# A change to a kernel

A Trainium2 kernel in raw Bass. Each change is traced through the code before it is run; then its result is given, and at the end why.

## The inputs

From the reference program:

~~~python
D_MODEL = 1024
BATCH = 1
SEQ = 512
DEPTH = 1
EPS = 1e-6
D_FF = 4 * D_MODEL
M_HEADS = 4
M_DV = D_MODEL // 8
M_DQK = M_DV // 2
M_CONV = 5
M_CHUNK = 128
A_HEADS = 4
A_NOPE = D_MODEL // 8
A_ROPE = D_MODEL // 16
A_DV = D_MODEL // 8
A_DH = A_NOPE + A_ROPE
Q_LORA = D_MODEL // 4
KV_LORA = D_MODEL // 8
ROPE_THETA = 10000.0
Q_BLOCK = 128
M_QK_W = M_HEADS * M_DQK
M_V_W = M_HEADS * M_DV
N_GATES = 4 * M_HEADS
D_MIX = M_HEADS * M_DV + A_HEADS * A_DV
IN_WIDTHS = (M_QK_W, M_QK_W, M_V_W, M_V_W, N_GATES, Q_LORA, KV_LORA, A_ROPE)
D_IN = M_QK_W * 2 + M_V_W * 2 + N_GATES + Q_LORA + KV_LORA + A_ROPE
ATTN_HEADS = 4
QK_DIM = 64
V_DIM = 2 * QK_DIM
ATTN_WIDTH = ATTN_HEADS * V_DIM
ROPE_DIM = QK_DIM // 4
ROPE_THETA_2 = 500000.0
HYENA_WIDTH = D_MODEL // 2
HYENA_ORDER = 2
FILTER_BANDS = 16
FILTER_EMB = 2 * FILTER_BANDS + 1
FILTER_HIDDEN = 64
DECAY_TARGET = 1e-2
FAST_DECAY_PCT = 0.3
SLOW_DECAY_PCT = 1.5
Q_COLS = ATTN_HEADS * 2 * QK_DIM
V_COLS = ATTN_WIDTH
def setup_inputs(seed=0):
    out = dict(first_inputs(seed))
    for name, value in second_inputs(seed + 1).items():
        if name != "x":
            out[name + "_2"] = value
    return out
def setup_inputs(seed=0):
    import zlib
    import numpy as np
    out = dict(_drawn_inputs(seed))
    spreads = {}
    factors = {'g_mix_norm': 3.462,
     'conv_b': 24.017,
     'g_mlstm_out': 5.836,
     'g_cq': 8.0,
     'g_ckv': 8.0,
     'g_q': 8.0,
     'g_k': 8.0,
     'g_ffn_norm': 2.9,
     'norm1_g_2': 6.399,
     'short_conv_b_2': 8.0,
     'q_norm_g_2': 8.0,
     'k_norm_g_2': 23.219,
     'lambda_q1_2': 42.627,
     'lambda_k1_2': 23.628,
     'lambda_q2_2': 7.674,
     'lambda_k2_2': 200.0,
     'subln_g_2': 200.0,
     'filt_b1_2': 8.0,
     'filt_b2_2': 8.0,
     'filt_b3_2': 8.0,
     'filt_freq_2': 8.0,
     'norm2_g_2': 15.886}
    for name, (base, spread) in spreads.items():
        noise = np.random.default_rng([zlib.crc32(name.encode()), seed]).standard_normal(out[name].shape)
        drawn = base * np.exp(spread * noise) if base else spread * noise
        out[name] = __import__('jax').numpy.asarray(drawn.astype(out[name].dtype))
    for name, factor in factors.items():
        out[name] = (out[name] * factor).astype(out[name].dtype)
    return out
~~~

## The kernel

This version passes the check below. Parts that the changes do not touch are left out, as marked.

~~~python
import collections
import itertools
from contextlib import ExitStack
import numpy as np
import concourse.bass as bass
from concourse import mybir
from concourse.alu_op_type import AluOpType as ALU
F = mybir.dt.float32
R = mybir.dt.float32r
I32 = mybir.dt.int32
ACT = mybir.ActivationFunctionType
AX = mybir.AxisListType.X
P = 128
# ... lines 14 to 29 left out
class Line:
    def __init__(self, e, name, sems, at, final):
        self.e, self.name, self.sems, self.at, self.final = e, name, sems, at, final
        self.n, self.passed = 0, {}
    def step(self, *key):
        self.n += 1
        if key:
            self.at[key] = (self.name, self.n)
        return self.sems[self.name], 1
    def also(self, *key):
        self.at[key] = (self.name, self.n)
    def wait_ge(self, *key):
        if not self.final and key not in self.at:
            return
        name, v = self.at[key]
        if v > self.passed.get(name, 0):
            self.e.wait_ge(self.sems[name], v)
            self.passed[name] = v
# ... lines 48 to 52 left out
        self.at[what, self.name] = (self.name, self.n)
# ... lines 54 to 63 left out
        self.src, self.shape, self.lo = src, shape, lo
        self.slot = self.high = self.before = self.high_before = self.high_after = None
def col_tiles(w, c0, nt, lo="gg"):
# ... lines 67 to 77 left out
class Weights:
    def __init__(self, I):
# ... lines 80 to 94 left out
        self.gt = [[col_tiles(W2, 3072 + o + jp * 256, 2) for o in (0, 1024)] for jp in range(4)]
        self.br = [[branch_tile(I[k][0], 2 * jp) for k in ("w_branch_attn_2", "w_branch_hyena_2")] for jp in range(4)]
# ... lines 97 to 102 left out
        for jp in range(4):
            t += self.gt[jp][0] + self.gt[jp][1] + self.br[jp]
# ... lines 105 to 114 left out
        self.place()
    def place(self):
        held = [self.filt[0], self.fout[0], self.tabF[0], self.tabI[0]]
        freed = [x for x in self.all if x not in held]
        freed.insert(freed.index(self.ff2[1][1][-1]) + 1, held[0])
        i = freed.index(self.qkv2[0][1]) + 1
        freed[i:i] = held[1:]
        slots, highs = [(s, None) for s in range(3)], [(h, None) for h in range(2)]
        split = [x for x in freed if x.lo]
        queue = split[:]
        for x in (x for x in self.all if x.lo):
            while not highs:
                y = queue.pop(0)
                highs.append((y.high, y))
                if y is self.o[1]:
                    highs.append((2, None))
            x.high, x.high_before = highs.pop(0)
            if x.high_before:
                x.high_after = ("used", x.high_before.n)
            elif x.high == 2:
                self.opened, x.high_after = x, ("mm", "bo", 15)
        last = split[-NB:]
        for x in self.all:
            while not slots:
                y = freed.pop(0)
                used = ("used", y.n)
                slots.append((y.slot, used))
                if y is self.o[1]:
                    slots += [(s, ("mm", "qT", 3, 1)) for s in range(3, NS)]
                if y in last:
                    slots.append((NS + y.high, used))
                if y is self.out2[1][1]:
                    slots += [(NS + NB, used), (NS + NB + 1, used), (NS + NB + 3, used)]
                if y is self.router[0]:
                    slots.append((NS + NB + 2, ("router rows",)))
            x.slot, x.before = slots.pop(0)
    def follow(self, x):
        return [y for y in self.all if y.high_before is x]
def program(nc, I, out, at, final):
    ctx = ExitStack()
    with ctx:
# ... lines 156 to 165 left out
        st = sb("st", [P, 512])
# ... lines 167 to 169 left out
        def place(off, n, shape=None, dt=F):
            assert off + n <= LW, (off + n, LW)
            v = nc.alloc_sbuf_tensor_at(f"m{next(names)}", [P, n], dt, offset=base + 4 * off)[:, :]
            return v if shape is None else view(v, *shape)
        top = [0]
        def A(n, shape=None, dt=F):
            o = top[0]
            top[0] += (n + 7) // 8 * 8
            return place(o, n, shape, dt)
# ... lines 179 to 195 left out
        slot_x = [place(o, CHUNK) for o in slot_at]
        slot_lo = [place(o, CHUNK, dt=R) for o in slot_at[:NS]]
        slot_hi = [place(o, CHUNK, dt=R) for o in high_at]
# ... lines 199 to 201 left out
        for x in w.all:
            x.raw = cut(slot_x[x.slot], x.shape)
            if x.lo:
                x.h, x.l = cut(slot_hi[x.high], x.shape), cut(slot_lo[x.slot], x.shape)
        def half(x, q):
            m = x.shape[1] // 2
            return slice(q * m, (q + 1) * m)
# ... lines 209 to 222 left out
        xn1 = place(mark_b1, 4096, (4, 1024))
# ... lines 224 to 229 left out
        rb = (slice(0, 4), slice(32, 36))
# ... lines 231 to 240 left out
        Q = place(3 * CHUNK, 3072, (4, 4, 192))
        KK = place(3 * CHUNK + 3072, 3072, (4, 4, 192))
        VV = place((NS + 2) * CHUNK, 2048, (4, 512))
# ... lines 244 to 246 left out
        QT = place(mark_b1, 2048, (4, 512))
        KT = place(mark_b1 + 2048, 2048, (4, 512))
        QR = place(mark_b1 + 4096, 1024, (2, 512))
        KR = kt.rearrange("p a b -> p (a b)").rearrange("p (a b) -> p a b", a=2)
        five = [place(mark_u + 512 * i, 512) for i in range(5)]
# ... lines 252 to 259 left out
        yh = (place(num0, 4096, (8, 512), R), place(mark_b1 + 5144, 4096, (8, 512), R))
        xn2 = place(mark_b1, 4096, (4, 1024))
# ... lines 262 to 265 left out
        rl = [A(512), place(hid0 + 1024, 512), place(hid0 + 1536, 512)]
        hid = [place(hid0, 512), place(hid0 + 512, 512)]
        tmpS = place(hid0 + 1024, 1024)
        fw = w.filt[0].raw
        xn3 = place(BASE + 4096, 4096, (4, 1024))
        top[0] = BASE
        u3 = (A(4096, (8, 512), R), A(4096, (8, 512), R))
        mark_b2 = top[0] + 2048
# ... lines 274 to 284 left out
        top[0] = mark_b2
        A(2048)
        QK2 = A(4096, (2, 4, 512))
        V2 = A(2048, (4, 512))
        EEb = A(3072)
        tmpQ = EEb[:, 0:2048]
        qkT2 = A(4096, (2, 4, 512))
        EE = [EEb[:, 512 * k:512 * k + 512] for k in range(6)]
        AT = [A(512), A(512)]
# ... lines 294 to 302 stand in the diff
        top[0] = BASE + 4096
        uh = A(4096, (4, 1024), R)
        ul = A(4096, (4, 1024), R)
        assert top[0] == mark_e
        A(1024)
        ulF = place(BASE + 8192, 4096, (4, 1024))
        u4 = (A(4096, (8, 512), R), A(4096, (8, 512), R))
        AF0, PO0 = A(64, (4, 16)), A(64, (4, 16))
        AR, WR, MK = (place(BASE + 512 * i, 512) for i in range(3))
# ... lines 312 to 321 left out
        XI = place(BASE, 2048, (8, 4, 64))
        GU = A(1024, (2, 512))
        assert top[0] <= LW8 - 3 * CHUNK
        def line(e, name):
            return Line(e, name, sems, at, final)
        def sync(e):
            s = line(e, "sp")
            for i in range(4):
                e.dma_start(X[:, i, :], I["x"][0, i * P:(i + 1) * P, :]).then_inc(sems[f"in_x{i}"], 16)
                at["x", i] = (f"in_x{i}", 16)
            e.dma_start(small[:, P:NSMALL], I["small"][:, P:NSMALL]).then_inc(sems["in_small"], 16)
            at["small",] = ("in_small", 16)
            loads = collections.Counter()
            for x in w.all:
                if x is w.out2[1][0]:
                    s.wait_ge("used", w.br[3][1].n)
                    e.dma_start(n2r, I["n2row"]).then_inc(sems["in_n2"], 16)
                    at["n2r",] = ("in_n2", 16)
                if x.before == ("router rows",):
                    s.wait_ge("used", w.router[0].n)
# ... lines 342 to 346 left out
                at["w", x.n] = (f"slot{x.slot}", loads[x.slot])
# ... lines 348 to 352 left out
        ps = {}
        def tensor(e):
            p = line(e, "pe")
            holder, turn = [None] * 8, collections.Counter()
            def take(*key, of=tuple(range(8))):
                b = of[turn[of] % len(of)]
                turn[of] += 1
                if holder[b]:
                    p.wait_ge("ev", *holder[b])
                holder[b] = key
                ps[key] = banks[b]
                return banks[b]
            def three(o, lh, ll, rh, rl, first, last):
                e.matmul(o, lh, rh, start=first, stop=False)
                e.matmul(o, ll, rh, start=False, stop=False)
                return e.matmul(o, lh, rl, start=False, stop=last)
# ... lines 369 to 383 left out
            def ft_tile(key, x, j0, u, N, fresh=False):
                m = x.shape[2] // P
                bs = [take(*key, j0 + j) for j in range(m)]
                for q in range(2):
                    p.wait_ge("lo", x.n, q)
                    ks = range(4 * q, 4 * q + 4)
                    for j, k in [(j, k) for k in ks for j in range(m)] if fresh else [(j, k) for j in range(m) for k in ks]:
                        p.wait_ge("u", N, k)
                        c = slice(j * P, (j + 1) * P)
                        r = three(bs[j][:, :], x.h[:, k, c], x.l[:, k, c], u[0][:, k, :], u[1][:, k, :], k == 0, k == 7)
                        if k == ks[-1]:
                            r.then_inc(*p.step("mm", *key, j0 + j, q))
                p.also("used", x.n)
            def tf_part(x, s, q, i, b, n, u, nk):
                c = slice(i * P, (i + 1) * P)
                for k in range(2 * q, 2 * q + 2):
                    r = three(b[:, 0:n], u[0][:, s + k, c], u[1][:, s + k, c], x.h[:, k, :], x.l[:, k, :],
                              s + k == 0, s + k == nk - 1)
                return r
            def tf_tile(key, x, s, n, u, nk, ready):
# ... lines 404 to 408 left out
                if s + 4 < nk:
                    for q in range(2):
                        p.wait_ge("lo", x.n, q)
                        for i in range(4):
                            tf_part(x, s, q, i, bs[i], n, u, nk).then_inc(*p.step())
                else:
                    p.wait_ge("lo", x.n, 0)
                    p.wait_ge("lo", x.n, 1)
# ... lines 417 to 419 left out
                p.also("used", x.n)
# ... lines 421 to 431 left out
            x, b = w.wg[0], take("gates")
            for k in range(8):
                p.wait_ge("lo", x.n, k // 4)
                p.wait_ge("u", "gmix", k)
                r = three(b[:, :], x.h[:, k, :], x.l[:, k, :], u1[0][:, k, :], u1[1][:, k, :], k == 0, k == 7)
            r.then_inc(*p.step("mm", "gates"))
            p.also("used", x.n)
            tf(("ck",), w.ck, 448, u1, all_u("gmix"))
            for j, x in enumerate(w.qk):
                ft_tile(("qk",), x, 2 * j, u1, "gmix")
# ... lines 442 to 458 left out
            p.also("used", vu.n)
# ... lines 460 to 466 left out
            p.also("used", vk.n)
# ... lines 468 to 483 left out
            def decays(h):
# ... lines 485 to 487 left out
                for c in range(4):
                    s = slice(c * P, (c + 1) * P)
# ... lines 490 to 524 left out
            for d in range(2):
                decays(d)
                rest = tuple(b for b in range(8) if holder[b][:2] not in (("qkm", d), ("D", d)))
                for hp in range(2):
                    for n in range(3):
                        c = n if d == 0 else 3 - n
                        b = take("st", d, hp, n, of=rest)
# ... lines 532 to 542 left out
            six, two = tuple(range(6)), (6, 7)
            def turn_head(h, name):
# ... lines 545 to 550 left out
                b = take(name, h, 0, of=six)
                flip4(b, lambda i: src[:, i, h, 0:128]).then_inc(*p.step("mm", name, h, 0))
                b = take(name, h, 1, of=six)
# ... lines 554 to 556 left out
            for s in range(21):
                if s < 16:
# ... lines 559 to 562 left out
                    b = take("s", s, of=six)
# ... lines 564 to 569 left out
                if 0 <= s - 3 < 16:
                    n = s - 3
                    b = take("pt", n, of=six)
                    p.wait_ge("pn", n)
                    flip4(b, lambda k: PP[n % 3][:, k * P:(k + 1) * P]).then_inc(*p.step("mm", "pt", n))
                if s >= 5:
                    n = s - 5
                    h, i = n // 4, n % 4
                    b = ps["bo", h] if i else take("bo", h, of=two)
# ... lines 579 to 585 left out
                if 14 <= s < 18:
                    h = s - 14
                    b = take("yt", h, of=six)
# ... lines 589 to 607 left out
            for hb in range(2):
                for j, x in enumerate(w.ff1[hb]):
                    ft_tile(("ff1", hb), x, 2 * j, u2, "gffn", fresh=hb == 0 and j == 0)
# ... lines 611 to 615 left out
            p.also("used", w.filt[0].n)
            p.mark("ffn")
            norm_turn("n1", xn3)
# ... lines 619 to 638 left out
            for j, x in enumerate(w.hy):
                ft_tile(("hy",), x, 2 * j, u3, "n1", fresh=j == 0)
                for i in ((0,), (1, 2), (3,), ())[j]:
                    filter_mm(0, i)
            for od in range(2):
# ... lines 644 to 660 left out
                if od == 0:
                    ft_tile(("hy",), w.hy2[0], 8, u3, "n1")
                else:
                    tf(("q2",), w.qkv2[0], 512, u3, all_u("n1"))
                p.wait_ge("w", w.tabI[0].n)
                for c in range(4):
                    b = take("iv", od, c)
                    p.wait_ge("fd", od, 1, c // 2)
                    cs = slice(c * P, (c + 1) * P)
# ... lines 670 to 678 left out
                if od == 0:
                    for i in range(4):
                        filter_mm(1, i)
                    ft_tile(("hy",), w.hy2[1], 10, u3, "n1")
            for x in (w.fout[0], w.tabF[0], w.tabI[0]):
                p.also("used", x.n)
            p.mark("hyena")
            tf(("k2",), w.qkv2[1], 512, u3, all_u("n1"))
            tf(("v2",), w.qkv2[2], 512, u3, all_u("n1"))
            for x in range(2):
                for h in range(4):
                    b = take("qk2", x, h)
# ... lines 691 to 709 stand in the diff
                    n = s - 5
                    h, i = n // 4, n % 4
                    b = ps["bo2", h] if i else take("bo2", h, of=two)
                    p.wait_ge("ev", "at", n)
                    if n == 0:
                        for k in range(4):
                            p.wait_ge("ev", "v2", k)
                    for k in range(4):
# ... lines 718 to 725 stand in the diff
                p.wait_ge("O4n")
                flip4(b, lambda q: O4[:, h, q * P:(q + 1) * P]).then_inc(*p.step("mm", "ot", h))
            p.mark("ot")
            for jp in range(4):
                if jp:
                    ft_tile(("gt", jp), w.gt[jp][0][0], 0, u3, "n1")
                    ft_tile(("gt", jp), w.gt[jp][1][0], 2, u3, "n1")
                for jj, z in ((0, 0), (0, 1), (1, 0), (1, 1)) if jp else ((0, 1), (1, 1), (0, 0), (1, 0)):
                    c, x = slice(jj * P, (jj + 1) * P), w.br[jp][z]
                    b = take("br", 2 * jp + jj, z)
                    p.wait_ge("lo", x.n, 0)
                    p.wait_ge("lo", x.n, 1)
                    for k in range(4):
                        p.wait_ge("oyh", 4 * z + k)
                        r = three(b[:, :], x.h[:, k, c], x.l[:, k, c], oyh[0][:, 4 * z + k, :], oyh[1][:, 4 * z + k, :],
                                  k == 0, k == 3)
                    r.then_inc(*p.step("mm", "br", 2 * jp + jj, z))
                    if jj:
                        p.also("used", x.n)
# ... lines 745 to 753 left out
            p.wait_ge("lo", x.n, 0)
            p.wait_ge("lo", x.n, 1)
            for k in range(8):
                c = slice(k * 16, (k + 1) * 16)
                p.wait_ge("u", "n2", k)
                r = three(b[0:16, :], x.h[:, c], x.l[:, c], u4[0][:, k, :], u4[1][:, k, :], k == 0, k == 7)
            r.then_inc(*p.step("mm", "lg"))
            p.also("used", x.n)
# ... lines 762 to 778 left out
            def gather(e0, s):
# ... lines 780 to 782 left out
                b = take("ga", e0, s, of=side)
# ... lines 784 to 789 left out
            def chunk(name, ex, s, act):
                x = w.ex["w_" + name, ex][s]
                b = take(name, ex, of=acc) if s == 0 else ps[name, ex]
# ... lines 793 to 798 left out
                p.also("used", x.n)
# ... lines 800 to 802 left out
            def fill(task):
                kind, ex, i = task
                o2 = O2[ex % 2].rearrange("p i a b -> p i (a b)")
                if kind == "turn":
                    b = take("o2T", ex, of=side)
                    p.wait_ge("o2", ex)
                    flip4(b, lambda k: o2[:, k, :]).then_inc(*p.step("mm", "o2T", ex))
                elif kind == "weigh":
                    b = take("gc", ex, of=side)
# ... lines 812 to 816 left out
                else:
                    bs = [take("sc", ex, i, n, of=side) for n in range(2)]
# ... lines 819 to 822 left out
                    for y in es:
                        for v in (EH, EL):
                            for n in range(2):
                                rows = slice(64 * n, 64 * n + 64)
# ... lines 827 to 829 left out
            def fold(ex):
                for z, name in enumerate(("gate", "up")):
                    b = take("fo", ex, z, of=side)
# ... lines 833 to 876 left out
        def scalar(e):
            a = line(e, "act")
            def act(o, i, f, *key, scale=1.0, bias=0.0, **k):
                e.activation(o, i, f, bias=bias, scale=scale, **k).then_inc(*a.step(*key))
            def copy(o, i, *key):
                e.copy(o, i).then_inc(*a.step(*key))
            def round_halves(x):
                if not x.lo:
# ... lines 885 to 888 left out
                for q in range(2):
                    s = half(x, q)
                    copy(x.h[:, s], x.raw[:, s], "hi", x.n, q)
# ... lines 892 to 910 left out
            def norm_out(N, hi, *keys):
# ... lines 912 to 914 left out
                for k in range(8):
                    a.wait_ge("T", N, k)
                    act(hi[:, k, :], ps["nT", N, k][:, :], ACT.Copy, "uhi", N, k, scale=sm(N, k, k + 1))
            def evac(o, *key, part=lambda b: b[:, :]):
                a.wait_ge("mm", *key)
                copy(o, part(ps[key]), "ev", *key)
            e.dma_start(small[:, 0:P], I["small"][:, 0:P]).then_inc(sems["in_ident"], 16)
            at["ident",] = ("in_ident", 16)
            e.dma_start(posi[:, :], I["pos"]).then_inc(sems["in_pos"], 16)
            at["pos",] = ("in_pos", 16)
# ... lines 925 to 935 left out
            def gate_rows():
                a.wait_ge("zero")
                a.wait_ge("mm", "gates")
                act(GB, ps["gates",][:, :], ACT.Identity, "ev", "gates", bias=sm("bg"))
# ... lines 940 to 942 left out
                act(LF, LF, ACT.Exp, "lf1", scale=-1.0)
# ... lines 944 to 1020 left out
            for i in range(4):
                a.wait_ge("mm", "ukv", i, 0)
                bv = view(ps["ukv", i, 0][:, :], 2, 256)
                copy(KK[:, i, 0:2, 0:128], bv[:, :, 0:128])
                copy(view(VV[:, i, :], 4, 128)[:, 0:2, :], bv[:, :, 128:256], "ev", "ukv", i, 0)
# ... lines 1026 to 1034 left out
            for i in range(4):
                a.wait_ge("mm", "o", i)
                act(og[:, i, :, :], view(ps["o", i][:, :], 4, 128), ACT.Sigmoid, "ev", "o", i)
                next(rows_, None)
# ... lines 1039 to 1050 left out
            for h in range(5):
                if h < 4:
                    for d in range(2):
# ... lines 1054 to 1058 left out
                        for c in range(4):
                            s = slice(c * P, (c + 1) * P)
                            act(E[:, s], ps["D", h, d][:, s], ACT.Exp, "ev", "D", h, d, bias=C1[:, c * P + k:c * P + k + 1])
# ... lines 1062 to 1073 left out
            def turn_head(h, name):
                a.wait_ge("mm", name, h, 0)
                if name == "kT":
                    act(KT[:, h, :], ps["kT", h, 0][:, :], ACT.Copy, "ev", "kT", h, 0, scale=sm("gkc"))
# ... lines 1078 to 1082 left out
            for s in range(22):
                if 0 <= s - 1 < 16:
                    n = s - 1
                    so = 176 + 4 * (n % 3)
# ... lines 1087 to 1089 left out
                    act(PP[n % 3], ps["s", n][:, :], ACT.Exp, "ev", "s", n, scale=SC, bias=st[:, so + 1:so + 2],
                        accum_out=st[:, so + 2:so + 3])
# ... lines 1092 to 1101 left out
                if 15 <= s < 19:
# ... lines 1103 to 1105 left out
                    act(yh[0][:, h, :], ps["yt", h][:, :], ACT.Copy, "yhi", h, scale=sm("gml", h, h + 1))
                if s >= 9 and s % 4 == 1:
# ... lines 1108 to 1110 left out
                    copy(yh[0][:, 4 + h, :], ps["bo", h][:, :], "yhi", 4 + h)
# ... lines 1112 to 1125 left out
            for hb in range(2):
                for t, x in enumerate(w.ff1[hb]):
                    after(x)
                    for j in (2 * t, 2 * t + 1):
# ... lines 1130 to 1141 left out
                        copy(HF[0][:, j, :], y, "hfhi", hb, j)
                for n in range(2):
# ... lines 1144 to 1147 left out
                    if hb and n:
                        a.wait_ge("mm", "ff1", 1, 15, 1)
                        left_squares("n1", ("X2", 1), xn3)
                        for i in range(4):
                            a.wait_ge("X2", 1, i, 1)
                            right_squares("n1", i, xn3)
                    after(w.ff2[hb][n][-1])
            a.mark("ffn")
            norm_out("n1", u3[0], "ffn")
            a.mark("norm3")
            sine(2)
            def decay(od):
                for i in range(4):
                    act(ZS[:, od, i, :], sm("delta"), ACT.Exp, "decay", od, i, scale=sm("tneg", i, i + 1))
            def transform_out(key, cos, sin):
                for i in range(2):
                    for s, o in ((0, cos), (1, sin)):
                        a.wait_ge("mm", *key, i, s, 1)
                        copy(o[:, 2 + i, :], ps[(*key, i, s, 1)][:, :], "ev", *key, i, s, 1)
            def short_conv(x, j0):
                for j in (j0, j0 + 1):
# ... lines 1169 to 1171 left out
                    copy(pb[j % 2][:, 1:513], ps["hy", j][:, :], "ev", "hy", j)
                    if j < 8:
                        a.wait_ge("pb0")
                        a.own()
                        act(zg[:, j, :], pb[j % 2][:, 0:512], ACT.Identity, "htap", j, scale=sm("scw", j * 3, j * 3 + 1),
                            bias=sm("scb", j, j + 1))
# ... lines 1178 to 1183 left out
            for od in range(2):
# ... lines 1185 to 1203 left out
                for c in range(4):
# ... lines 1205 to 1208 left out
                    act(y, zg[:, c, :].rearrange("p (t q) -> p q t", q=2), ACT.Copy, "sk", od, c,
                        scale=sm("skip", 4 * od + c, 4 * od + c + 1))
# ... lines 1211 to 1217 left out
            act(st[:, 200:202], st[:, 200:202], ACT.Exp, "lam1")
            for z, name in enumerate(("q2", "k2", "v2")):
# ... lines 1220 to 1228 left out
                if z < 2:
                    so = 208 + 32 * z
                    a.wait_ge("qkms", z)
                    act(st[:, so:so + 32], st[:, so:so + 32], ACT.Sqrt, "qkrt", z)
# ... lines 1233 to 1236 left out
            a.wait_ge_all("qk2")
            for s in range(22):
                if 0 <= s - 1 < 16:
                    n = s - 1
                    for m in range(2):
                        x = 2 * (n % 3) + m
                        so = 272 + 4 * x
# ... lines 1244 to 1251 stand in the diff
                        a.wait_ge("mm", "bo2", n - 2)
                    evac(AT[n % 2], "at", n)
                    if n % 4 == 3:
                        k = n // 4
                        copy(oyh[0][:, 4 + k, :], hyT[:, k, :], "oyhi", 4 + k)
                if s >= 6 and (s - 6) % 4 == 3:
                    h = (s - 6) // 4
                    a.wait_ge("mm", "bo2", 4 * h + 3)
                    copy(O4[:, h, :], ps["bo2", h][:, :], "ev", "bo2", h)
# ... lines 1261 to 1263 left out
                        act(OQ, O4[:, h, q * P:(q + 1) * P], ACT.Square, "o4sq", accum_out=st[:, c:c + 1])
            a.mark("attend2")
            after(w.gt[0][0][0])
            a.wait_ge("o4ms")
            act(st[:, 304:320], st[:, 304:320], ACT.Sqrt, "o4rt")
            a.mark("ot")
            def gate(jp, j):
# ... lines 1271 to 1279 stand in the diff
                act(oyh[0][:, h, :], ps["ot", h][:, :], ACT.Copy, "oyhi", h, scale=sm("subln"))
            a.wait_ge_all("ot")
            for jp in range(4):
                if jp:
                    after(w.gt[jp][0][0])
                    gate(jp, 0)
                    gate(jp, 1)
                after(w.gt[jp][1][0])
# ... lines 1288 to 1290 left out
                for jj in range(2):
                    j = 2 * jp + jj
# ... lines 1293 to 1295 left out
                    copy(mg[0][:, j, :], tmpG[0], "mghi", j)
                after(w.br[jp][0])
                after(w.br[jp][1])
# ... lines 1299 to 1310 left out
            for i in range(4):
                a.wait_ge("ulf", i)
                copy(uh[:, i, :], ulF[:, i, :], "uh", i)
            after(w.router[0])
            a.wait_ge("af0")
            act(AF0, AF0, ACT.Exp, "af1")
# ... lines 1317 to 1323 left out
            def gate_out(ex):
# ... lines 1325 to 1327 left out
                copy(GU[:, 0, :], ps["gate", ex][:, :], "ev", "gate", ex)
# ... lines 1329 to 1346 left out
            for ex in range(16):
# ... lines 1348 to 1369 left out
                act(EH[ex % 2], ps["down", ex][:, :], ACT.Copy, "eh", ex, scale=gc[:, ex:ex + 1])
        def vector(e):
            v = line(e, "dve")
            def tt(o, x, y, op, *key):
                e.tensor_tensor(o, x, y, op).then_inc(*v.step(*key))
            def ts(o, x, s1, s2, op0, op1, *key):
                if op1 is None:
                    e.tensor_scalar(o, x, s1, None, op0).then_inc(*v.step(*key))
                else:
                    e.tensor_scalar(o, x, s1, s2, op0, op1).then_inc(*v.step(*key))
            def stt(o, x, s, y, op0, op1, *key):
                e.scalar_tensor_tensor(o, x, s, y, op0, op1).then_inc(*v.step(*key))
            def red(o, x, op, *key, neg=False):
                e.tensor_reduce(o, x, AX, op, negate=neg).then_inc(*v.step(*key))
            def recip(o, x, *key):
                e.reciprocal(o, x).then_inc(*v.step(*key))
            def copy(o, x, *key):
                e.tensor_copy(o, x).then_inc(*v.step(*key))
            def fill_with(o, c, *key):
                e.memset(o, c).then_inc(*v.step(*key))
            def evac(o, *key, part=lambda b: b[:, :]):
                v.wait_ge("mm", *key)
                copy(o, part(ps[key]), "ev", *key)
            def rest_halves(x):
                if x.lo:
                    for q in range(2):
                        if x.lo[q] == "v":
                            s = half(x, q)
                            v.wait_ge("hi", x.n, q)
                            tt(x.l[:, s], x.raw[:, s], x.h[:, s].bitcast(F), ALU.subtract, "lo", x.n, q)
# ... lines 1400 to 1402 left out
            def mean_square(off, n, width, *key, scale=1.0):
                c = st[:, off:off + n]
                ts(c, c, scale ** -2 / width, EPS * scale ** -2, ALU.mult, ALU.add, *key)
            def norm_tile(N, i, xn):
                c = st[:, i:i + 1]
                v.wait_ge("sq", N, i)
                mean_square(i, 1, 1024, "ms", N, i)
                v.wait_ge("sqrt", N, i)
                recip(c, c)
                v.own()
                ts(xn[:, i, :], X[:, i, :], c, None, ALU.mult, None, "xn", N, i)
            def left_means(N):
                v.wait_ge("sq0", N)
                mean_square(432, 4, 1024, "ms0", N)
            def norm_halves(N, i, xn):
# ... lines 1418 to 1421 left out
                recip(c, c)
                v.own()
                ts(xn[:, i, :], X[:, i, :], c, None, ALU.mult, None, "xn", N, i)
            def norm_out(N, u, *keys):
                for k in keys:
                    v.wait_ge_all(k)
                for k in range(8):
# ... lines 1429 to 1431 left out
                    v.also("ev", "nT", N, k)
# ... lines 1433 to 1457 left out
            def sine(li):
# ... lines 1459 to 1461 left out
                copy(y, dd, "hid", li)
# ... lines 1463 to 1471 left out
            def max_of_rows(b, off, scale, *key):
                m = st[:, off + 1:off + 2]
                red(m, b[:, :], ALU.max, neg=True)
                v.own()
                ts(m, m, scale, None, ALU.mult, None, *key)
# ... lines 1477 to 1485 left out
            copy(posf, posi[:, :])
# ... lines 1487 to 1491 left out
            def gate_rows():
                v.wait_ge("lf1")
                ts(LF, LF, 1.0, None, ALU.add, None, "lf2")
                yield
                v.wait_ge("lf3")
                stt(LF, GB, 0.0, LF, ALU.min, ALU.subtract)
                copy(LIr[0:4, :], GB[0:4, :])
                copy(LIr[32:36, :], GB[32:36, ::-1])
# ... lines 1500 to 1698 left out
            def rows_norm():
# ... lines 1700 to 1716 left out
                yield
                yield
                v.wait_ge("hrt")
                recip(st[:, 160:176], st[:, 160:176], "hrs")
# ... lines 1721 to 1726 left out
            next(rows_norm_)
            for s in range(23):
                if 0 <= s - 2 < 16:
                    n = s - 2
                    so = 176 + 4 * (n % 3)
                    v.wait_ge("ev", "s", n)
                    recip(st[:, so:so + 1], st[:, so + 2:so + 3])
                    v.own()
                    ts(PP[n % 3], PP[n % 3], st[:, so:so + 1], None, ALU.mult, None, "pn", n)
                if 0 <= s - 1 < 16:
                    n = s - 1
                    v.wait_ge("mm", "s", n)
                    max_of_rows(ps["s", n], 176 + 4 * (n % 3), SC, "mx", n)
# ... lines 1740 to 1746 left out
                if s > 1:
                    next(rows_norm_, None)
                if s >= 6 and (s - 6) % 4 == 3:
# ... lines 1750 to 1752 left out
                    v.also("yh", 4 + h)
                if 15 <= s < 19:
# ... lines 1755 to 1759 left out
                    v.also("yh", h)
            v.mark("attend1")
            v.wait_ge_all("attend1")
            def add_rows(mm, key, n, i):
# ... lines 1764 to 1766 left out
                v.also(*key, i, n)
# ... lines 1768 to 1779 left out
            for hb in range(2):
# ... lines 1781 to 1788 left out
                for n in range(2):
# ... lines 1790 to 1794 left out
                    if hb and n:
                        left_means("n1")
                    for i in range(4):
                        add_rows(("ff2", hb, n), ("X2", hb), n, i)
                        if hb and n:
                            norm_halves("n1", i, xn3)
# ... lines 1801 to 1803 left out
            norm_out("n1", u3, "ffn")
# ... lines 1805 to 1819 left out
            def short_conv(j):
# ... lines 1821 to 1830 left out
                if j < 4:
                    v.also("z", 0, j)
# ... lines 1833 to 1843 left out
            def spectra(od, i, hf):
                c = slice(256 * hf, 256 * hf + 256)
# ... lines 1846 to 1916 left out
            red(st[:, 200:202], lt, ALU.add, "lam0")
            v.wait_ge("lam1")
            stt(st[:, 202:203], st[:, 200:201], 0.8 - 0.6 * 1.0, st[:, 201:202], ALU.add, ALU.subtract)
            for z, name in enumerate(("q2", "k2")):
# ... lines 1921 to 1927 left out
                Z4 = view(QK2[:, z].rearrange("p a b -> p (a b)"), 4, 8, 64)
                T3 = view(tmpQ, 32, 64)
                so = 208 + 32 * z
                rs = st[:, so:so + 32]
                for i in (0, 2):
                    v.wait_ge("ev", name, i)
                v.own()
                tt(T3, Z3, Z3, ALU.mult)
# ... lines 1936 to 1942 stand in the diff
                tt(Z3, Z3, rs.unsqueeze(2).to_broadcast([P, 32, 64]), ALU.mult)
                v.own()
                tt(Z3, Z3, sm("kn" if z else "qn").unsqueeze(1).to_broadcast([P, 32, 64]), ALU.mult)
                for i in range(4):
                    rt = [view(tmpQ[:, 256 * i + 64 * k:256 * i + 64 * k + 64], 8, 8) for k in range(4)]
                    rot(Z4[:, i, :, 0:8], Z4[:, i, :, 8:16], sm("cos2", 8 * i, 8 * i + 8).unsqueeze(1).to_broadcast([P, 8, 8]),
                        sm("sin2", 8 * i, 8 * i + 8).unsqueeze(1).to_broadcast([P, 8, 8]), *rt, "qkn", z)
            for x in w.qkv2[2]:
                after(x)
            for x in range(2):
                for h in (0, 2):
# ... lines 1954 to 1976 stand in the diff
                v.wait_ge("oyhi", k)
                tt(oyh[1][:, k, :], hyT[:, k - 4, :], oyh[0][:, k, :].bitcast(F), ALU.subtract, "oyh", k)
            after(w.gt[0][0][0])
            v.wait_ge("o4sq")
            mean_square(304, 16, 128, "o4ms", scale=0.8)
            v.wait_ge("o4rt")
            recip(st[:, 304:320], st[:, 304:320])
# ... lines 1984 to 1986 left out
            for h in range(4):
# ... lines 1988 to 1990 left out
                v.also("oyh", h)
            v.mark("ot")
            v.wait_ge_all("ot")
            for jp in range(4):
                if jp:
                    after(w.gt[jp][0][0])
                after(w.gt[jp][1][0])
                for jj in range(2):
                    j = 2 * jp + jj
                    for z in range(2):
# ... lines 2001 to 2007 stand in the diff
                    v.wait_ge("mghi", j)
                    tt(mg[1][:, j, :], tmpG[0], mg[0][:, j, :].bitcast(F), ALU.subtract, "mg", j)
                after(w.br[jp][0])
                after(w.br[jp][1])
            v.mark("branch")
            for n in range(2):
                after(w.out2[n][0])
                if n:
# ... lines 2016 to 2025 left out
            copy(AR[0:16, :], ps["lg",][0:16, :], "ev", "lg")
            lg = view(ps["lgT",][:, 0:64], 4, 16)
            v.wait_ge("mm", "lgT")
            red(st[:, 320:324], lg, ALU.max)
            v.own()
            tt(AF0, lg, st[:, 320:324].unsqueeze(2).to_broadcast([P, 4, 16]), ALU.subtract, "af0")
            v.also("ev", "lgT")
            v.wait_ge("af1")
            red(st[:, 324:328], AF0, ALU.add)
            v.own()
            recip(st[:, 324:328], st[:, 324:328])
# ... lines 2037 to 2039 left out
            copy(AR[0:16, :], ps["afT",][0:16, :], "ev", "afT")
# ... lines 2041 to 2055 left out
            copy(PO0, view(ps["po",][:, 0:64], 4, 16), "ev", "po")
            v.mark("router")
            v.wait_ge_all("router")
            copy(AF, AF0, "af2")
            copy(PO, PO0)
# ... lines 2061 to 2077 left out
            def up_out(ex):
# ... lines 2079 to 2081 left out
                copy(GU[:, 1, :], ps["up", ex][:, :], "ev", "up", ex)
            def fill(task):
# ... lines 2084 to 2086 left out
                elif kind == "scatter":
                    v.wait_ge("mm", "sc", ex, i)
                    for n in range(2):
# ... lines 2090 to 2093 left out
                        v.also("X4", i, n)
            def fold(ex):
# ... lines 2096 to 2099 left out
                v.also("hs", ex)
# ... lines 2101 to 2105 left out
            for ex in range(16):
# ... lines 2107 to 2134 left out
                v.also("ev", "down", ex)
            for task in scatters(15):
                fill(task)
        def gpsimd(e):
# ... lines 2139 to 2141 left out
            def rest_halves(x):
                if x.lo:
                    for q in range(2):
                        if x.lo[q] == "g":
                            s = half(x, q)
                            g.wait_ge("hi", x.n, q)
                            sub(x.l[:, s], x.raw[:, s], x.h[:, s].bitcast(F), "lo", x.n, q)
# ... lines 2149 to 2203 left out
            g.wait_ge("mm", "at", 15)
# ... lines 2205 to 2207 left out
            after(*w.gt[0][0])
            g.mark("branch")
            for jp in range(4):
                if jp:
                    after(*w.gt[jp][0])
                after(*w.gt[jp][1], *w.br[jp])
# ... lines 2214 to 2240 left out
def small_operands(inp):
# ... lines 2242 to 2281 left out
    lo, hi = np.log(1e-2) / 1.5, np.log(1e-2) / 0.3
# ... lines 2283 to 2339 left out
~~~

## The check

Each version is built for the chip and then run in the instruction-level simulator with its race detector on. The run must end, and the outputs must be finite and agree with the reference within bounds. A version can fail by a data race, a semaphore race, a deadlock, NaN or inf, wrong values, a read of memory that it has not written, or a refusal by the build. The simulator fills memory that was never written with NaN and refuses most reads of bytes that still belong to an earlier tile.

## Change 1, to the kernel above

~~~diff
--- before.py
+++ after.py
@@ -294,9 +294,10 @@
         OQ = A(128)
         O4 = QK2[:, 0]
         top[0] = mark_b2 + 2048
+        gt0 = place(mark_b2, 2048, (4, 512))
         oyh = (A(4096, (8, 512), R), A(4096, (8, 512), R))
         mg = (place(mark_b2 - 2048, 4096, (8, 512), R), A(4096, (8, 512), R))
-        gt = A(2048, (4, 512))
+        gates = (gt0, A(2048, (4, 512)))
         tmpG = [A(512) for _ in range(2)]
         xn4 = place(BASE, 4096, (4, 1024))
         n2r = place(BASE + 12288, 1024)
@@ -691,19 +692,34 @@
                     p.wait_ge("qkn", x)
                     flip4(b, lambda i: QK2[:, x, i, h * P:(h + 1) * P]).then_inc(*p.step("mm", "qk2", x, h))
             p.mark("qk2")
+            def gates_between():
+                x = w.gt[0][0][0]
+                for j in range(2):
+                    b = take("gt", 0, j, of=(5,))
+                    for k in range(8):
+                        p.wait_ge("lo", x.n, k // 4)
+                        p.wait_ge("u", "n1", k)
+                        c = slice(j * P, (j + 1) * P)
+                        r = three(b[:, :], x.h[:, k, c], x.l[:, k, c], u3[0][:, k, :], u3[1][:, k, :], k == 0, k == 7)
+                        if k == 7:
+                            r.then_inc(*p.step("mm", "gt", 0, j, 1))
+                        if j and k == 7:
+                            p.also("used", x.n)
+                        yield
+            between, five_banks = gates_between(), tuple(range(5))
             for s in range(21):
                 if s < 16:
                     h, i = s // 4, s % 4
                     for m in range(2):
                         o = 64 * m
-                        b = take("s2", s, m, of=six)
+                        b = take("s2", s, m, of=five_banks)
                         p.wait_ge("ev", "qk2", 0, h)
                         p.wait_ge("ev", "qk2", 1, h)
                         e.matmul(b[:, :], qkT2[o:o + 64, 0, h, i * P:(i + 1) * P], qkT2[o:o + 64, 1, h, :],
                                  start=True, stop=True).then_inc(*p.step("mm", "s2", s, m))
                 if 0 <= s - 3 < 16:
                     n = s - 3
-                    b = take("at", n, of=six)
+                    b = take("at", n, of=five_banks)
                     p.wait_ge("an", n)
                     flip4(b, lambda k: EE[2 * (n % 3)][:, k * P:(k + 1) * P]).then_inc(*p.step("mm", "at", n))
                 if s >= 5:
@@ -718,8 +734,9 @@
                         r = e.matmul(b[:, i * P:(i + 1) * P], AT[n % 2][:, k * P:(k + 1) * P], V2[:, k, h * P:(h + 1) * P],
                                      start=k == 0, stop=k == 3)
                     r.then_inc(*p.step("mm", "bo2", n))
+                if s and s != 9:
+                    next(between, None)
             p.mark("attend2")
-            ft_tile(("gt", 0), w.gt[0][0][0], 0, u3, "n1")
             ft_tile(("gt", 0), w.gt[0][1][0], 2, u3, "n1")
             for h in range(4):
                 b = take("ot", h)
@@ -1244,8 +1261,11 @@
                         if n > 2:
                             a.wait_ge("an", n - 3) if m else a.wait_ge("mm", "at", n - 3)
                         a.wait_ge("mx2", n, m)
-                        act(EE[x], ps["s2", n, m][:, :], ACT.Exp, "ev", "s2", n, m, scale=0.125, bias=st[:, so + 1:so + 2],
+                        act(EE[x], ps["s2", n, m][:, :], ACT.Exp, "ev", "s2", n, m, bias=st[:, so + 1:so + 2],
                             accum_out=st[:, so + 2:so + 3])
+                if s == 9:
+                    a.wait_ge("mm", "gt", 0, 0, 1)
+                    copy(gt0[:, 0, :], ps["gt", 0, 0][:, :], "ev", "gt", 0, 0)
                 if 0 <= s - 4 < 16:
                     n = s - 4
                     if n > 1:
@@ -1271,9 +1291,10 @@
                 if jp:
                     a.wait_ge("gate", 2 * jp - 2 + j % 2, j // 2)
                 a.wait_ge("mm", "gt", jp, j, 1)
-                act(gt[:, j, :], ps["gt", jp, j][:, :], ACT.Sigmoid, "ev", "gt", jp, j)
+                act(gates[jp > 0][:, j, :], ps["gt", jp, j][:, :], ACT.Sigmoid, "ev", "gt", jp, j)
             a.wait_ge_all("attend2")
-            for j in range(4):
+            act(gt0[:, 0, :], gt0[:, 0, :], ACT.Sigmoid, "ev", "gt", 0, 0)
+            for j in range(1, 4):
                 gate(0, j)
             for h in range(4):
                 a.wait_ge("mm", "ot", h)
@@ -1936,7 +1957,7 @@
                 v.own()
                 red(rs, T3, ALU.add)
                 v.own()
-                mean_square(so, 32, 64, "qkms", z)
+                mean_square(so, 32, 64, "qkms", z, scale=1.0 if z else 0.125)
                 v.wait_ge("qkrt", z)
                 recip(rs, rs)
                 v.own()
@@ -1954,23 +1975,23 @@
                     evac(qkT2[:, x, h, :], "qk2", x, h)
             v.mark("qk2")
             for s in range(18):
+                if 0 <= s - 1 < 16:
+                    n = s - 1
+                    for m in range(2):
+                        so = 273 + 4 * (2 * (n % 3) + m)
+                        v.wait_ge("mm", "s2", n, m)
+                        red(st[:, so:so + 1], ps["s2", n, m][:, :], ALU.max, "mx2", n, m, neg=True)
                 if 0 <= s - 2 < 16:
                     n = s - 2
                     x = n % 3
                     s0, s1 = 272 + 8 * x, 276 + 8 * x
                     v.wait_ge("ev", "s2", n, 0)
-                    recip(st[:, s0:s0 + 1], st[:, s0 + 2:s0 + 3])
                     v.wait_ge("ev", "s2", n, 1)
-                    recip(st[:, s1:s1 + 1], st[:, s1 + 2:s1 + 3])
+                    recip(st[:, s0:s0 + 5:4], st[:, s0 + 2:s0 + 7:4])
                     v.own()
                     ts(EE[2 * x + 1], EE[2 * x + 1], st[:, s1:s1 + 1], st[:, 202:203], ALU.mult, ALU.mult)
                     v.own()
                     stt(EE[2 * x], EE[2 * x], st[:, s0:s0 + 1], EE[2 * x + 1], ALU.mult, ALU.subtract, "an", n)
-                if 0 <= s - 1 < 16:
-                    n = s - 1
-                    for m in range(2):
-                        v.wait_ge("mm", "s2", n, m)
-                        max_of_rows(ps["s2", n, m], 272 + 4 * (2 * (n % 3) + m), 0.125, "mx2", n, m)
             v.mark("attend2")
             v.wait_ge("mm", "at", 15)
             for k in (5, 7):
@@ -2001,7 +2022,7 @@
                         v.own()
                         v.wait_ge("mm", "br", j, z)
                         v.wait_ge("ev", "gt", jp, 2 * z + jj)
-                        tt(tmpG[z], ps["br", j, z][:, :], gt[:, 2 * z + jj, :], ALU.mult, "ev", "br", j, z)
+                        tt(tmpG[z], ps["br", j, z][:, :], gates[jp > 0][:, 2 * z + jj, :], ALU.mult, "ev", "br", j, z)
                         v.also("gate", j, z)
                     v.own()
                     tt(tmpG[0], tmpG[0], tmpG[1], ALU.add, "merged", j)
~~~

### Trace

1. The diff, hunk by hunk.
- Hunk 1: adds `gt0` at `mark_b2`, 2048 words. The old `gt` becomes `gates[1]` at its old offset.
- Hunk 2: PE gains the generator `gates_between` on bank 5. `s2` and `at` rotate over banks 0 to 4.
- Hunk 3: PE calls `next(between, None)` at s = 1..8 and 10..20. The `ft_tile` for `w.gt[0][0][0]` goes away.
- Hunk 4: ACT drops `scale=0.125` from the Exp. At s == 9 it copies `ps["gt", 0, 0]` to `gt0[:, 0, :]` under the key `"ev", "gt", 0, 0`.
- Hunk 5: `gate` writes `gates[jp > 0]`. A Sigmoid in place on `gt0[:, 0, :]`, also under `"ev", "gt", 0, 0`, follows `wait_ge_all("attend2")`. The gate loop starts at j = 1.
- Hunk 6: the query mean square takes `scale=0.125`.
- Hunk 7: on DVE the max moves before the reciprocal, `max_of_rows` becomes one negated `red`, and the two reciprocals become one strided one.
- Hunk 8: the DVE product reads `gates[jp > 0]`.

2. Space of `gt0`. Relative to `mark_b2`, attention has an unnamed `A(2048)` at 0..2048, `QK2` at 2048..6144, `V2` at 6144..8192, `EEb` at 8192..11264, `qkT2` at 11264..15360, and `AT` at 15360..16384. So `gt0` lies in the unnamed piece and touches none of the named attention buffers. The old `gt` at 14336..16384 overlaps `qkT2` and `AT`, which explains a separate buffer for an early copy. Does `hyT` live at `mark_b2`? Its definition is in lines left out, so this stays open. `mg[0]` covers -2048..2048, so `mg[0][:, 4:8, :]` is the same memory as `gt0`. Rows 4 to 7 are written for j >= 4, while `gt0` is read only for jp = 0. The `merged` step on DVE for j = 4 comes after those reads; the ACT wait for it is in lines left out.

3. Generator trips on PE. At s = 1 it takes bank 5 for key `("gt", 0, 0)` and runs k = 0. At s = 8 it runs k = 7 and steps `"mm", "gt", 0, 0, 1`. s = 9 is skipped. At s = 10 it resumes after the yield, moves to j = 1 and calls `take("gt", 0, 1, of=(5,))`. At s = 17 it would run k = 7, with `p.also("used", x.n)` directly after the step, so the slot release names the right count. Does the open group in bank 5 suffer from matmuls in between? Those go to banks 0..4 and 6, 7. The Trainium skill's PSUM page limits the clearing of written-bits to the bank of the output, so the partial sum survives.

4. The wait inside the second take. `holder[5]` is `("gt", 0, 0)`, so PE runs `p.wait_ge("ev", "gt", 0, 0)` at s = 10. Which ACT count does that key give? `step` does `self.at[key] = (self.name, self.n)`, a plain overwrite. Two ACT instructions carry the key: the copy at s == 9 (count c1) and the Sigmoid after the attend2 barrier (count c2 > c1).

5. Which of the two does PE see? `wait_ge` skips an unknown key only when `not self.final`. On the final pass it evaluates `self.at[key]`, so PE's waits for ACT events issued later in the tracing need a table filled by a previous pass. `holder`-based waits on `"ev"` are all of this kind, since `tensor` is defined and used before the ACT body supplies those keys. A table filled by a whole pass holds the last write, c2. If ACT were traced first in the final pass, its complete trace would again leave c2. Could `if v > self.passed.get(name, 0)` drop the wait? PE's earlier waits on ACT name earlier instructions, each needed for work before s = 10, so `passed` is below c2. The wait for c2 is emitted.

6. Can ACT reach c2 while PE is at s = 10? PE at s = 10 has already issued s2 for 10, `at` for 7 and `bo2` for 5, then blocks in the generator. ACT at s = 11 has `evac(AT[n % 2], "at", n)` with n = 7, which can proceed. ACT at s = 12 has n = 8 and waits for `"mm", "at", 8`. PE issues that at its s = 11, behind the blocked wait. Its Exp for n = 11 at s = 12 likewise needs s2 11, issued by PE at s = 11. ACT therefore stops in its loop, well before the Sigmoid. PE waits for c2 from ACT and ACT waits for an `at` or s2 result from PE: a cycle.

7. Is another engine able to break it? The PE counter is raised by PE's own steps and the ACT counter by ACT's own instructions. DVE at n = 11 waits for `"mm", "s2", 11, m`, so it stops too. No reordering helps: PE's matmuls are behind the wait in its stream. The skill's TensorE page lets only LDWEIGHTS be pulled ahead, and matmuls stay in program order.

8. Does the first use of the key on the ACT side avoid this? At s == 9 ACT waits for `"mm", "gt", 0, 0, 1`, stepped by PE at s = 8, so that copy runs. It frees the bank in fact, at c1, but the table no longer names c1.

9. The scaling. `mean_square` with scale 0.125 multiplies by 64 / 64 and adds 64 * EPS. The root is 8 times the rms, and its reciprocal gives q / 8. The logits are then already scaled, and the negated max is the right bias without `scale`. This closes with equal mathematics.

10. The DVE statistics. For x = 0, the `red` writes 273 or 277. `recip` reads `272 + 2 : 272 + 7 : 4` = 274, 278 and writes 272, 276, both of two elements. Both Exp events are waited for before it, and `v.own()` remains before the scalars are read. The max for n = s - 1 uses another n % 3 than the reciprocal for n = s - 2, so the reordering causes no column clash.

11. The consumer of gate 0. DVE waits for `"ev", "gt", jp, 2 * z + jj`. For j = 0 it needs the Sigmoid value, and c2 serves that read. The same key cannot also serve the bank release, which is the conflict of steps 4 to 6. The in-place Sigmoid's ordering behind the copy rests on `wait_ge_all("attend2")`, whose helper body is left out; this is never reached.

12. Weighing. The possible overlap of `gt0` with live hyena data is unresolved. The double use of `"ev", "gt", 0, 0` is certain on every schedule: PE at s = 10 waits for an ACT instruction that lies behind results PE has yet to produce. The forecast is a deadlock in the second attention loop.

Verdict before the run: it deadlocks (chance of passing: 4 in 100).

### Result

The version deadlocked.

~~~text
DeadlockException: Deadlock detected!
simulate(): machine quiescent with 44 timeline(s) still parked — deadlock:
  core 0 I-10680: parked on SemWait { wait: SyncWait { sync_type: semaphore, id: 100, ant_name: Some("pe"), wait_mode: sem_ge_imm, wait_value: Some(592), wait_reg: None }, receive_overhead_ns: 7 }
  core 0 I-11600: parked on SemWait { wait: SyncWait { sync_type: semaphore, id: 100, ant_name: Some("pe"), wait_mode: sem_ge_imm, wait_value: Some(617), wait_reg: None }, receive_overhead_ns: 8 }
  core 0 I-309: parked on SemWait { wait: SyncWait { sync_type: semaphore, id: 100, ant_name: Some("pe"), wait_mode: sem_ge_imm, wait_value: Some(616), wait_reg: None }, receive_overhead_ns: 0 }
  core 0 I-4765: parked on SemWait { wait: SyncWait { sync_type: semaphore, id: 102, ant_name: Some("act"), wait_mode: sem_ge_imm, wait_value: Some(582), wait_reg: None }, receive_overhead_ns: 29 }
[cut]
~~~

## Trying a fix

Steps 4 to 6 found it. I-4765, likely PE's bank-5 wait, is parked on act at 582, likely the Sigmoid's count. The copy must keep `"ev", "gt", 0, 0`; the Sigmoid needs its own key, and the DVE product must wait for it.

~~~diff
--- before.py
+++ after.py
@@ -1294,5 +1294,5 @@
                 act(gates[jp > 0][:, j, :], ps["gt", jp, j][:, :], ACT.Sigmoid, "ev", "gt", jp, j)
             a.wait_ge_all("attend2")
-            act(gt0[:, 0, :], gt0[:, 0, :], ACT.Sigmoid, "ev", "gt", 0, 0)
+            act(gt0[:, 0, :], gt0[:, 0, :], ACT.Sigmoid, "sig0")
             for j in range(1, 4):
                 gate(0, j)
@@ -2023,4 +2023,5 @@
                         v.wait_ge("mm", "br", j, z)
                         v.wait_ge("ev", "gt", jp, 2 * z + jj)
+                        v.wait_ge("sig0")
                         tt(tmpG[z], ps["br", j, z][:, :], gates[jp > 0][:, 2 * z + jj, :], ALU.mult, "ev", "br", j, z)
                         v.also("gate", j, z)
~~~

PE at s = 10 now waits for the copy at s == 9, which needs only the PE step of s = 8, so the cycle is open. DVE asks for `sig0` before each product, but it has already passed that count through its waits for `oyhi` 0 to 3, which ACT issues after the Sigmoid. The remaining risk is space: `gt0` at `mark_b2` may cover data such as `hyT`, whose placement is left out. The deadlock would have hidden that. Its reuse by `mg[0]` comes later, so a pass is likely. Chance of passing: 85 in 100.

The patched version passed the check.

The run confirms that separate keys remove the deadlock; the patched version was not run on a chip. The patch cures the fault and gives up nothing: the early copy stays, and DVE's waits for `sig0` emit nothing. "The copy must keep" goes too far: the two results need different keys, and either may take the new one if its waiters follow.

## Why change 1 failed

The rule is in the code: `self.at[key] = (self.name, self.n)` keeps one count per key, the last one written. Before change 1, one Sigmoid in `gate` both drained the bank and gave the final value, so one count served both waiters.

A chip would hang too: the Trainium skill's page on debugging hangs lists unsatisfiable semaphore waits as a cause.

The trace in hindsight. Steps 4 to 6 decided it. Steps 4 and 6 hold, and so does what step 5 concludes for bank 5. Step 5 goes too far where it says that the `holder`-based waits on `"ev"` all name ACT events: DVE supplies some of those keys, such as `"ev", "br", j, z`.

Step 5 inferred how the table is filled, since the driver of the passes is left out. The deadlock and the pass of the patched version agree with it. Step 2 left open whether `gt0` overlaps live hyena data, and rested the `mg` reuse on a left-out wait. The patched version keeps that placement and passes, which settles both for the check. Step 11 left the ordering of the in-place Sigmoid to an unseen helper body; the patched version passes with it.

To carry over. When a change gives a result a second producer under an existing event key, check which count the key table keeps and every wait that uses the key, including the bank-release wait inside `take`. An early drain and a later final value need separate keys if PE must reuse the bank between them.
